# A change to a kernel

A Trainium2 kernel in raw Bass. Each change is traced through the code before it is run; then its result is given, and at the end why.

## The inputs

From the reference program:

~~~python
D_MODEL = 1024
BATCH = 1
SEQ = 512
DEPTH = 1
HEAD_DIM = 64
A_HEADS = 4
IDX_HEADS = 8
IDX_DIM = 32
DSA_TOPK_MAX = 256
B_HEADS = 4
B_KV_HEADS = 2
WINDOW = 128
C_HEADS = 4
MOBA_BLOCK = 256
MOBA_TOPK = 3
MOBA_Q_CHUNK = 64
D_HEADS = 4
Q_BLOCK = 128
N_BRANCH = 4
BRANCH_WIDTH = 4 * HEAD_DIM
PEER_HEADS = 8
N_KEYS = 128
N_EXPERTS = N_KEYS * N_KEYS
PEER_QDIM = 128
PEER_TOPK = 16
PEER_CHUNK = 128
LN_EPS = 1e-5
NEG_INF = -1e30
DEEPNORM_ALPHA = (2 * DEPTH) ** 0.25
DEEPNORM_BETA = (8 * DEPTH) ** -0.25
IN_WIDTHS = (
    A_HEADS * HEAD_DIM, HEAD_DIM, HEAD_DIM,
    IDX_HEADS * IDX_DIM, IDX_DIM, IDX_HEADS,
    B_HEADS * HEAD_DIM, B_KV_HEADS * HEAD_DIM, B_KV_HEADS * HEAD_DIM,
    C_HEADS * HEAD_DIM, C_HEADS * HEAD_DIM, C_HEADS * HEAD_DIM,
    D_HEADS * HEAD_DIM, D_HEADS * HEAD_DIM, D_HEADS * HEAD_DIM,
    N_BRANCH * D_MODEL,
)
IN_COLS = sum(IN_WIDTHS)
V_COLUMN_GROUPS = (2, 8, 11, 14)
kernel_name = 'hybrid_dsa_swa_moba_stickbreak_peer'
def setup_inputs(seed: int = 0) -> dict:
    key = jax.random.key(seed)
    ks = jax.random.split(key, 13)
    nrm = lambda k, shape: jax.random.normal(k, shape, jnp.float32)
    x = nrm(ks[0], (BATCH, SEQ, D_MODEL))
    bounds = np.concatenate([[0], np.cumsum(IN_WIDTHS)])
    col_scale = np.ones((IN_COLS,), np.float32)
    for gi in V_COLUMN_GROUPS:
        col_scale[bounds[gi]:bounds[gi + 1]] = DEEPNORM_BETA
    w_in = nrm(ks[1], (DEPTH, D_MODEL, IN_COLS)) * (D_MODEL ** -0.5) * jnp.asarray(col_scale)
    w_branch = nrm(ks[2], (DEPTH, N_BRANCH, BRANCH_WIDTH, D_MODEL)) * (BRANCH_WIDTH ** -0.5 * DEEPNORM_BETA)
    w_out = nrm(ks[3], (DEPTH, D_MODEL, D_MODEL)) * (D_MODEL ** -0.5 * DEEPNORM_BETA)
    attn_sinks = 0.5 * nrm(ks[4], (DEPTH, B_HEADS))
    ln1_g = 1.0 + 0.02 * nrm(ks[5], (DEPTH, D_MODEL))
    ln1_b = 0.02 * nrm(ks[6], (DEPTH, D_MODEL))
    peer_wq = nrm(ks[7], (DEPTH, D_MODEL, PEER_HEADS * PEER_QDIM)) * (D_MODEL ** -0.5)
    peer_subkeys = nrm(ks[8], (DEPTH, PEER_HEADS, 2, N_KEYS, PEER_QDIM // 2)) * ((PEER_QDIM // 2) ** -0.5)
    peer_u = nrm(ks[9], (DEPTH, N_EXPERTS, D_MODEL)) * (D_MODEL ** -0.5 * DEEPNORM_BETA)
    peer_v = nrm(ks[10], (DEPTH, N_EXPERTS, D_MODEL)) * ((PEER_HEADS * PEER_TOPK) ** -0.5 * DEEPNORM_BETA)
    ln2_g = 1.0 + 0.02 * nrm(ks[11], (DEPTH, D_MODEL))
    ln2_b = 0.02 * nrm(ks[12], (DEPTH, D_MODEL))
    return {'x': x, 'w_in': w_in, 'w_branch': w_branch, 'w_out': w_out, 'attn_sinks': attn_sinks,
            'ln1_g': ln1_g, 'ln1_b': ln1_b, 'peer_wq': peer_wq, 'peer_subkeys': peer_subkeys,
            'peer_u': peer_u, 'peer_v': peer_v, 'ln2_g': ln2_g, 'ln2_b': ln2_b}
def setup_inputs(seed=0):
    import zlib
    import numpy as np
    out = dict(_drawn_inputs(seed))
    spreads = {}
    factors = {'attn_sinks': 8.0,
     'ln1_g': 2.697,
     'ln1_b': 2.731,
     'peer_wq': 4.89,
     'peer_subkeys': 4.872,
     'peer_u': 5.183,
     'peer_v': 4.875,
     'ln2_g': 2.827,
     'ln2_b': 2.887}
    for name, (base, spread) in spreads.items():
        noise = np.random.default_rng([zlib.crc32(name.encode()), seed]).standard_normal(out[name].shape)
        drawn = base * np.exp(spread * noise) if base else spread * noise
        out[name] = jnp.asarray(drawn.astype(out[name].dtype))
    for name, factor in factors.items():
        out[name] = (out[name] * factor).astype(out[name].dtype)
    return out
~~~

## The kernel

This version passes the check below. Parts that the changes do not touch are left out, as marked.

~~~python
import concourse.bass as bass
from concourse import mybir
F32 = mybir.dt.float32
F32R = mybir.dt.float32r
U32 = mybir.dt.uint32
ALU = mybir.AluOpType
ACT = mybir.ActivationFunctionType
P = 128
S = 512
NT = S // P
DM = 1024
KC = DM // P
HD = 64
SCALE = HD ** -0.5
NH = 4
IH, ID = 8, 32
IDX_SCALE = (IH * ID) ** -0.5
TOPK = 128
EH, EK = 8, 16
NK = 128
ALPHA = 2.0 ** 0.25
EPS = 1e-5
BIG = 1.0e30
UNSEEN = -2.0e38
TAKEN = -3.0e38
SLOPES = [2.0 ** (-8.0 * i / 12) for i in range(1, 13)]
N_IDX = 3
N_FIRST = N_IDX + 6
N_FILL = 29
N_ATT = N_FIRST + N_FILL
N_MERGE = 24
U_OUT = N_ATT + N_MERGE
U_WQ = U_OUT + KC
U_EXP = U_WQ + KC
U_VAL = U_EXP + P
U_END = U_VAL + P
RAW = 4
HI_AHEAD = 3
LO_AHEAD = 2
TOK = 32
BANK_EXP = N_ATT + 16
DT = S - P
NB = DT // TOK
N_QUAD = DT // 4
FIRST_UNITS, ROUTE_UNITS, MARK_UNITS = 16, 14, 16
TAIL = FIRST_UNITS + 3 * (ROUTE_UNITS + MARK_UNITS)
MARK_DOTS = 16
TAIL_DOTS = 92
U_SLOTS, V_SLOTS = 5, 6
V_GELU = 20
KEPT = 8
GATE_GROUP, GELU_GROUP = 16, 4
def routed_at(j):
    return FIRST_UNITS + (j - 1) * (ROUTE_UNITS + MARK_UNITS)
def lo_plan():
    plan, pool, dve = {}, 0, 0
    for n in range(U_EXP + LO_AHEAD, U_END):
        k = n - LO_AHEAD - U_EXP
        if k < FIRST_UNITS or (k < TAIL and (k - FIRST_UNITS) % (ROUTE_UNITS + MARK_UNITS) < ROUTE_UNITS):
            pool += 1
            plan[n] = ("pool", pool)
        else:
            dve += 1
            plan[n] = ("dve", dve)
    return plan
def right_by(q):
    return ("dve", q // 4 + 1) if q % 4 == 3 else ("act", q + 1 - (q + 1) // 4)
HEADS = [("C", h) for h in range(NH)] + [("D", h) for h in range(NH)] + \
        [("B", h) for h in range(NH)] + [("A", h) for h in range(NH)]
Y_SLOT = {"A": 0, "B": 2, "C": 4, "D": 6}
SET = {"C": 0, "B": 0, "D": 6, "A": 6}
SLOPE = {"A": SLOPES[0::3], "B": SLOPES[1::3], "C": SLOPES[2::3]}
V_CHUNK = {"A": 0, "C": 1, "D": 3, "B": 5}
UNITS = [("proj", s) for s in (6, 7, 9)] + [("proj", s) for s in range(6)] + \
# ... lines 75 to 78 left out
V_UNITS = {2: (9, 0), 7: (4, 1), 8: (5, 2), 13: (10, 3), 14: (11, 4), 20: (4, 5)}
QK_DONE = {"C": 7, "D": 13, "B": 20, "A": 27}
MERGE = []
# ... lines 82 to 86 left out
Y_SPLIT = {(12, 1): (0, 1), (13, 0): (2,), (13, 1): (3,), (14, 0): (4,), (14, 1): (5,), (15, 0): (6,)}
def keys_of(kind, t):
    return (max(t - 1, 0) * P, (1 if t == 0 else 2) * P) if kind == "B" else (0, (t + 1) * P)
def row_at(kind, t):
    return 2 * P * t if kind == "B" else P * t * (t + 1) // 2
def col_at(kt):
    return S * kt - P * kt * (kt - 1) // 2
# ... lines 94 to 110 left out
def peer_block(nc, xT, x_rows, w_units, u_units, v_rows, u_rows, sinks, ln1_g, ln1_b, subk, ln2_g, ln2_b,
# ... lines 112 to 115 left out
    def at(name, kb, shape, dt=F32):
        return nc.alloc_sbuf_tensor_at(name, shape, dt, offset=base + int(kb * 1024))
# ... lines 118 to 122 left out
    R = 80
# ... lines 124 to 147 left out
    mean_var = small[:, 104:112].rearrange("p (t s) -> p t s", t=4)
    var_eps = small[:, 112:116]
    stdev = small[:, 116:120]
    rstd = small[:, 120:124]
    newton = small[:, 124:128]
    y_hi = [at(f"y_hi{g}", R + kb, [P, S], F32R) for g, kb in enumerate((32, 34, 0, 2, 4, 6, 8, 10))]
    y_lo = [at(f"y_lo{g}", R + kb, [P, S], F32R) for g, kb in enumerate((12, 14, 18, 20, 22, 26, 28, 30))]
    x_tok = at("x_tok", R + 68, [P, NT, DM])
# ... lines 156 to 189 left out
    own = [at(f"own{i}", R + 108 + 4 * i, [P, DM]) for i in range(2)]
# ... lines 191 to 197 left out
    ps = nc.alloc_psum_tensor("ps", [P, 8, S], F32)
    def sem(name):
        return nc.alloc_semaphore(name)
    const_in, kidx_in, xtok_in, ln_in, sk_in, ln2_in, out_done = (sem(n) for n in (
        "const_in", "kidx_in", "xtok_in", "ln_in", "sk_in", "ln2_in", "out_done"))
    x_in = [sem(f"x_in{i}") for i in range(4)]
    raw_in = [sem(f"raw_in{i}") for i in range(RAW)]
    hi_done, lo_done, unit_done, bank_read = (sem(n) for n in ("hi_done", "lo_done", "unit_done", "bank_read"))
# ... lines 206 to 217 left out
    ffn_full, norm2_set, scaled2_set, last_set = (sem(n) for n in ("ffn_full", "norm2_set", "scaled2_set", "last_set"))
    var_set, std_set, h_set, hT_full, hT_hi, hT_lo = (sem(n) for n in (
        "var_set", "std_set", "h_set", "hT_full", "hT_hi", "hT_lo"))
    sk_zero, sk_hi_set, sk_lo_set, q_hi_set, q_lo_set, sub_full, sub_set = (sem(n) for n in (
        "sk_zero", "sk_hi_set", "sk_lo_set", "q_hi_set", "q_lo_set", "sub_full", "sub_set"))
    lo_pool, lo_dve = sem("lo_pool"), sem("lo_dve")
    gelu_out = [sem(f"gelu_out{i}") for i in range(2)]
    route_step, gexp_in, gexp_done, pick_set, pickT_full, pickT_set = (sem(n) for n in (
        "route_step", "gexp_in", "gexp_done", "pick_set", "pickT_full", "pickT_set"))
    match_set, right_act, right_dve, gate_full, gate_read = (sem(n) for n in (
        "match_set", "right_act", "right_dve", "gate_full", "gate_read"))
    stage_out = [sem(f"stage_out{i}") for i in range(2)]
    eid_set, dot_done, own_gelu, fma_done = (sem(n) for n in ("eid_set", "dot_done", "own_gelu", "fma_done"))
    u_in = [sem(f"u_in{i}") for i in range(U_SLOTS)]
    v_in = [sem(f"v_in{i}") for i in range(V_SLOTS)]
    gate_back = [sem(f"gate_back{i}") for i in range(2)]
    gelu_back = [sem(f"gelu_back{i}") for i in range(2)]
    gh_set, gh_hi_set, gh_lo_set, var2_set, std2_set, out_set = (sem(n) for n in (
        "gh_set", "gh_hi_set", "gh_lo_set", "var2_set", "std2_set", "out_set"))
    def wait_lo(engine, n):
        if n < U_EXP + LO_AHEAD:
            engine.wait_ge(lo_done, n + 1)
        else:
            by, count = lo_by[n]
            engine.wait_ge(lo_pool if by == "pool" else lo_dve, count)
    def pair_slot(p):
        return Y_SLOT[HEADS[2 * p][0]] + p % 2
    def branch_bank(c, n):
        return ps[:, (2 + n if c >= NH else (7, 6, 4, 5)[n] if c % 2 else (2, 3, 0, 1)[n]), :]
    def score_bank(s):
        return ps[:, 2 + s % 2, :]
    def softmax_index(u):
        return u if u < 4 else u - 4
    def keys_scored(u, i):
        return 3 - i if HEADS[u][0] == "D" else i
    with nc.Block() as block:
        @block.sync
        def _(sp):
            def load_unit(n, src):
                if n >= RAW:
                    wait_lo(sp, n - RAW)
                sp.dma_start(raw[:, n % RAW, :], src).then_inc(raw_in[n % RAW], 16)
# ... lines 260 to 265 left out
            for n in range(RAW, U_OUT):
                load_unit(n, w_units[n])
                if n == U_OUT - 6:
                    sp.wait_ge(y_lo_set, 8)
                    sp.dma_start(x_tok[:], x_rows.rearrange("(t p) d -> p t d", p=P)).then_inc(xtok_in, 16)
            for n in range(U_OUT, U_OUT + 4):
                load_unit(n, w_units[n])
            sp.wait_ge(unit_done, U_OUT)
            sp.dma_start(ln_g[:], ln1_g.to_broadcast([P, DM])).then_inc(ln_in, 16)
            sp.dma_start(ln_b[:], ln1_b.to_broadcast([P, DM])).then_inc(ln_in, 16)
# ... lines 276 to 281 left out
            def load_gates(g, part):
                if g >= 2:
                    sp.wait_ge(gh_set, GATE_GROUP * (g - 1))
                slot = g % 2
                if g == 0:
# ... lines 287 to 296 left out
            def load_gelu(m):
                sp.wait_ge(gh_set, GELU_GROUP * (m - 1))
                for s in range(2):
                    sp.wait_ge(gelu_out[s], 16 * (2 * m - 2))
                first = GELU_GROUP * m - KEPT
                sp.dma_start(gelu_in[m % 2][:], gelu_d[:, first:first + GELU_GROUP, :])\
                    .then_inc(gelu_back[m % 2], 16)
# ... lines 304 to 312 left out
            for j in range(P):
                load_unit(U_VAL + j, v_rows[:, (j - KEPT) % P, :])
                if j == 5:
                    sp.wait_ge(unit_done, U_VAL)
                    sp.dma_start(ln2_gt[:], ln2_g.to_broadcast([P, DM])).then_inc(ln2_in, 16)
                    sp.dma_start(ln2_bt[:], ln2_b.to_broadcast([P, DM])).then_inc(ln2_in, 16)
                if j % GELU_GROUP == 0 and j >= 8 and j // GELU_GROUP < P // GELU_GROUP:
                    load_gelu(j // GELU_GROUP)
# ... lines 321 to 323 left out
            for t in range(NT):
                if t < NT - 1:
                    sp.wait_ge(out_set, t + 1)
                else:
                    sp.wait_ge(last_set, 1)
                sp.dma_start(out[t * P:(t + 1) * P, :], x_tok[:, t, :]).then_inc(out_done, 16)
            sp.wait_ge(out_done, 16 * NT)
        @block.gpsimd
        def _(pool):
            step = [0]
            def link(ins):
                step[0] += 1
                ins.then_inc(const_step, 1)
                pool.wait_ge(const_step, step[0])
            def select(t, op, fill, base, pattern, mult):
                link(pool.affine_select(out=t, in_=t, compare_op=op, fill=fill, base=base, pattern=pattern,
                                        channel_multiplier=mult))
            def split_lo(n, in_loop=0):
                pool.wait_ge(hi_done, in_loop + n + 1)
                pool.tensor_tensor(w_lo[:, n % RAW, :], raw[:, n % RAW, :], w_hi[:, n % RAW, :].bitcast(F32),
                                   ALU.subtract).then_inc(lo_done, 1)
            def times_g(t, g_tile, norm_sem, done):
                pool.wait_ge(norm_sem, t + 1)
                pool.tensor_tensor(x_tok[:, t, :], x_tok[:, t, :], g_tile[:], ALU.mult).then_inc(done, 1)
            exact = dict(allow_small_or_imprecise_dtypes=True)
            link(pool.memset(ident[:], 0.0))
# ... lines 350 to 369 left out
            for n in range(4, U_EXP + LO_AHEAD):
# ... lines 371 to 377 left out
                if n == U_OUT + 4:
                    pool.wait_ge(unit_done, U_OUT)
                    pool.memset(sk_raw[:], 0.0).then_inc(sk_zero, 1)
                split_lo(n)
            def expert_lo(k):
                n = U_EXP + k + LO_AHEAD
                pool.wait_ge(hi_done, n + 1)
                pool.tensor_tensor(w_lo[:, n % RAW, :], raw[:, n % RAW, :], w_hi[:, n % RAW, :].bitcast(F32),
                                   ALU.subtract).then_inc(lo_pool, 1)
            def get_u(e):
                if e >= U_SLOTS:
                    pool.wait_ge(dot_done, e - U_SLOTS + 1)
                elif e == 3:
                    pool.wait_ge(pick_set, 2)
                pool.indirect_dma_start(
                    out=u_got[e % U_SLOTS][:], out_offset=None, in_=u_rows,
                    in_offset=bass.IndirectOffsetOnAxis(ap=eid[:, e:e + 1], axis=0)).then_inc(u_in[e % U_SLOTS], 16)
            def get_v(e):
                if e >= V_SLOTS:
                    pool.wait_ge(fma_done, e - V_SLOTS + 1)
                pool.indirect_dma_start(
                    out=v_got[e % V_SLOTS][:], out_offset=None, in_=v_rows.rearrange("p a d -> (p a) d"),
                    in_offset=bass.IndirectOffsetOnAxis(ap=eid[:, e:e + 1], axis=0)).then_inc(v_in[e % V_SLOTS], 16)
# ... lines 401 to 417 left out
            for e in range(P):
                get_v(e)
            pool.wait_ge(ln2_in, 32)
            for t in range(NT - 1):
                times_g(t, ln2_gt, norm2_set, scaled2_set)
                pool.wait_ge(scaled2_set, t + 1)
                pool.tensor_tensor(x_tok[:, t, :], x_tok[:, t, :], ln2_bt[:], ALU.add).then_inc(out_set, 1)
        @block.scalar
        def _(act):
            def split_hi(n):
                act.wait_ge(raw_in[n % RAW], 16 * (n // RAW + 1))
                if n >= RAW:
                    act.wait_ge(unit_done, n - RAW + 1)
                act.activation(w_hi[:, n % RAW, :], raw[:, n % RAW, :], ACT.Copy).then_inc(hi_done, 1)
            def projected(n):
                kind, k = UNITS[n]
                act.wait_ge(unit_done, n + 1)
                act.activation(projT[:, k, :] if kind == "proj" else gates[:, k, :], ps[:, n % 2, :], ACT.Copy)\
                    .then_inc(bank_read, 1)
            def v_to_tokens(n):
                i = plan["v", n][0]
                act.wait_ge(tp_full, i + 1)
                act.activation(v_tok[:, V_UNITS[n][1]], ps[:, 4 + i % 2, :].rearrange("p (t c) -> p t c", t=NT),
                               ACT.Copy).then_inc(tp_read_act, 1)
            def relu_scores(first):
                for s in range(first, first + 4):
                    act.wait_ge(score_full, s + 1)
                    if s >= 2:
                        act.wait_ge(idx_added, s - 1)
                    n = (s // IH + 2) * P
                    act.activation(tmp[:, s % 2, :n], score_bank(s)[:, :n], ACT.Relu, scale=IDX_SCALE)\
                        .then_inc(relu_done, 1)
            def exponents(u, half):
                kind, h = HEADS[u]
                if kind != "D":
                    su = softmax_index(u)
                    act.wait_ge(nbias_set, 2 * su + half + 1)
                    for t in (2 * half, 2 * half + 1):
# ... lines 456 to 459 left out
                        if kind == "B":
                            act.activation(esink[:, u % 2, t:t + 1], sink_t[:, h:h + 1], ACT.Exp,
                                           bias=nbias[:, u % 2, t:t + 1]).then_inc(sink_exp, 1)
                else:
                    d = 4 * (u - 4) + 2 * half
# ... lines 465 to 490 left out
            def unit(n):
                if n + HI_AHEAD < U_END:
                    split_hi(n + HI_AHEAD)
                projected(n)
# ... lines 495 to 534 left out
            for k, (kind, c) in enumerate(MERGE):
# ... lines 536 to 538 left out
                if kind == "gate":
                    act.wait_ge(unit_done, n + 1)
                    act.wait_ge(merge_step, 4 * (c // 4 - NH) + 1)
                    act.activation(gates[:, c - 16, :], ps[:, late % 2, :], ACT.Sigmoid).then_inc(bank_read, 1)
# ... lines 543 to 550 left out
            act.activation(sk_hi[:], sk_raw[:], ACT.Copy).then_inc(sk_hi_set, 1)
            def root(t, var_sem, std_sem):
                act.wait_ge(var_sem, t + 1)
                act.activation(stdev[:, t:t + 1], var_eps[:, t:t + 1], ACT.Sqrt).then_inc(std_sem, 1)
            def hT_high(t):
                act.wait_ge(hT_full, t + 1)
                act.activation(tok_hi[:, :, t * P:(t + 1) * P],
                               ps[:, 2 * t:2 * t + 2, :].rearrange("p a (c q) -> p (a c) q", c=4), ACT.Copy)\
                    .then_inc(hT_hi, 1)
# ... lines 560 to 571 left out
            for h in range(EH):
                n = U_WQ + h
                if h >= 1:
                    split_hi(n + HI_AHEAD)
                act.wait_ge(unit_done, n + 1)
                act.activation(q_hi[:, h, :], ps[:, h, :], ACT.Copy).then_inc(q_hi_set, 1)
            for f in range(16):
# ... lines 579 to 581 left out
            def gelu_of(j):
                act.wait_ge(unit_done, U_EXP + j + 1)
                kept = j - (P - KEPT)
                if kept >= 0:
                    to = gelu_in[kept // GELU_GROUP][:, kept % GELU_GROUP, :]
                    act.activation(to, ps[:, j % 2, 0:DT], ACT.Gelu).then_inc(bank_read, 1)
                else:
                    if j >= 2:
                        act.wait_ge(gelu_out[j % 2], 16 * (j // 2))
                    act.activation(gelu_t[:, j % 2, :], ps[:, j % 2, 0:DT], ACT.Gelu).then_inc(bank_read, 1)
                    act.wait_ge(bank_read, BANK_EXP + j + 1)
                    act.dma_start(gelu_d[:, j, :], gelu_t[:, j % 2, :]).then_inc(gelu_out[j % 2], 16)
            def expert_unit(j):
                split_hi(U_EXP + j + HI_AHEAD)
                gelu_of(j)
            def scale_match(q):
                s, quad = q % 4, q % 32
                act.wait_ge(match_set, q + 1)
                for t in range(4):
                    tok = slice(4 * quad + t, 4 * quad + t + 1)
                    ins = act.activation(right[:, s, t, :], match[:, s, t, :], ACT.Copy, scale=g_T[:, tok])
                ins.then_inc(right_act, 1)
            def take_gates(q):
                body, quad = q // 8, q % 8
                act.wait_ge(gate_full, q + 1)
                if quad == 0 and body >= 2:
                    act.wait_ge(stage_out[body % 2], 16 * (body // 2))
                act.activation(stage[body % 2][:, :, 4 * quad:4 * quad + 4],
                               ps[:, 2 + q % 4, :].rearrange("p (t j) -> p j t", t=4), ACT.Copy).then_inc(gate_read, 1)
                if quad == 7:
                    store_gates(body)
            def store_gates(body):
                act.wait_ge(gate_read, 8 * body + 8)
                act.dma_start(gate_d[body].rearrange("p j t -> p (j t)"),
                              stage[body % 2][:].rearrange("p j t -> p (j t)")).then_inc(stage_out[body % 2], 16)
            def gate_exp(b):
                act.wait_ge(gexp_in, b + 1)
                act.activation(pick[:, 2, :], pick[:, 2, :], ACT.Exp).then_inc(gexp_done, 1)
# ... lines 620 to 626 left out
                    if k == 0 and b > 1:
                        take_gates(32 * (b - 1) - 2)
                        take_gates(32 * (b - 1) - 1)
                    if k == ROUTE_UNITS - 3:
                        gate_exp(b)
                for k in range(MARK_UNITS):
                    j, q = routed_at(b) + ROUTE_UNITS + k, 32 * (b - 1) + 2 * k
                    if k > 0:
                        take_gates(q - 2)
                        take_gates(q - 1)
                    split_hi(U_EXP + j + HI_AHEAD)
                    for quad in (q, q + 1):
                        if right_by(quad)[0] == "act":
                            scale_match(quad)
                    gelu_of(j)
            def gh_high(j):
                act.wait_ge(gh_set, j + 1)
                if j >= 4:
                    act.wait_ge(unit_done, U_VAL + j - 3)
                act.activation(gh_hi[:, j % 4, :], gh[:, j % 2, :], ACT.Copy).then_inc(gh_hi_set, 1)
            for j in range(TAIL, P):
                expert_unit(j)
                if j == TAIL:
                    take_gates(N_QUAD - 2)
                    take_gates(N_QUAD - 1)
                if j >= P - 3:
                    gh_high(j - (P - 3))
            for j in range(P):
                if U_VAL + j + HI_AHEAD < U_END:
                    split_hi(U_VAL + j + HI_AHEAD)
                if j + 3 < P:
                    gh_high(j + 3)
                if j == V_GELU:
                    act.wait_ge(dot_done, P)
                    act.activation(h_own[:], h_own[:], ACT.Gelu).then_inc(own_gelu, 1)
            for t in range(NT):
                root(t, var2_set, std2_set)
        @block.vector
        def _(dve):
            step = [0]
            def link(ins):
                step[0] += 1
                ins.then_inc(dve_step, 1)
                dve.wait_ge(dve_step, step[0])
            for c in range(0, KC, 2):
                dve.wait_ge(x_hi, c // 2 + 1)
                dve.tensor_tensor(tok_lo[:, c:c + 2, :], x_raw[:, c:c + 2, :], tok_hi[:, c:c + 2, :].bitcast(F32),
                                  ALU.subtract).then_inc(x_lo, 1)
            dve.wait_ge(const_in, 16)
            link(dve.tensor_scalar(sink8, sink_t, 1.0 / SCALE, None, ALU.mult))
            dve.wait_ge(consts, 1)
            link(dve.tensor_copy(dist_a[:, 0:P], dist[:, S - P:S]))
# ... lines 679 to 693 left out
            def choose_keys(r):
                t = r // (TOPK // 8) + 1
                n, o = (t + 1) * P, row_at("A", t)
                left_over = dist_a[:, o:o + n]
                link(dve.max(top8, left_over))
                link(dve.match_replace(left_over, top8, left_over, TAKEN))
                if r % (TOPK // 8) == TOPK // 8 - 1:
                    link(dve.tensor_scalar(left_over, left_over, 0.5 * (TAKEN + UNSEEN), BIG, ALU.is_gt, ALU.mult))
                    link(dve.tensor_tensor(left_over, left_over, dist[:, S - n:S], ALU.add))
# ... lines 703 to 738 left out
            def scores_end(u, half):
                kind, h = HEADS[u]
                if kind != "D":
# ... lines 742 to 748 left out
                    for t in (2 * half, 2 * half + 1):
                        n, o = keys_of(kind, t)[1], row_at(kind, t)
                        dve.tensor_scalar(row[u % 2][:, o:o + n], row[u % 2][:, o:o + n], rinv[:, u % 2, t:t + 1],
                                          None, ALU.mult).then_inc(probs_set, 1)
                else:
                    d = 4 * (u - 4) + 2 * half
# ... lines 755 to 766 left out
            def weights(u, half):
                if HEADS[u][0] != "D":
                    return
                for i in (2 * half, 2 * half + 1):
                    kt = keys_scored(u, i)
                    o, n = col_at(kt), S - kt * P
                    idx = plan["u", u, i][0]
                    dve.wait_ge(tp_full, idx + 1)
                    dve.tensor_tensor(colw[:, o:o + n], ps[:, 4 + idx % 2, :n], row[2 + u % 2][:, o:o + n],
                                      ALU.add).then_inc(tp_read_dve, 1)
            def store_y(p):
                dve.wait_ge(pv_done, 2 * p + 2)
                dve.tensor_copy(y[:, pair_slot(p), :], ps[:, 6 + p % 2, :]).then_inc(y_set, 1)
            def y_low(p, y_):
                dve.wait_ge(y_hi_set, p + 1)
                dve.tensor_tensor(y_lo[pair_slot(p)][:], y_, y_hi[pair_slot(p)][:].bitcast(F32), ALU.subtract)\
                    .then_inc(y_lo_set, 1)
# ... lines 784 to 803 left out
            for c in range(KC):
                for k, n in enumerate((2, 3, 1, 0)):
                    if k < 3:
                        dve.wait_ge(branch_full, 3 * c + k + 1)
                    else:
                        dve.wait_ge(unit_done, N_ATT + MERGE.index(("branch", c)) + 1)
                    if c < NH:
                        dve.wait_ge(sig_kept, c + 1)
                    else:
                        dve.wait_ge(bank_read, N_ATT + 4 * (c - NH) + n + 1)
                    slot = (4 * c + n) % 16
                    dve.tensor_tensor(prod[n][:], branch_bank(c, n), gates[:, slot, :], ALU.mult).then_inc(dve_step, 1)
                    step[0] += 1
                dve.wait_ge(dve_step, step[0])
                dve.tensor_tensor(prod[0][:], prod[0][:], prod[1][:], ALU.add).then_inc(merge_step, 1)
                dve.wait_ge(merge_step, 4 * c + 1)
                dve.tensor_tensor(prod[2][:], prod[2][:], prod[3][:], ALU.add).then_inc(merge_step, 1)
                dve.wait_ge(merge_step, 4 * c + 2)
                dve.tensor_tensor(prod[0][:], prod[0][:], prod[2][:], ALU.add).then_inc(merge_step, 1)
                dve.wait_ge(merge_step, 4 * c + 3)
                dve.tensor_copy(m_hi[:, c, :], prod[0][:]).then_inc(merge_step, 1)
                dve.wait_ge(merge_step, 4 * c + 4)
                dve.tensor_tensor(m_lo[:, c, :], prod[0][:], m_hi[:, c, :].bitcast(F32), ALU.subtract).then_inc(m_set, 1)
                dve.wait_ge(m_set, c + 1)
            def norm(t, add, var_sem, std_sem, done, meanwhile=lambda: None):
                z, one = x_tok[:, t, :], slice(t, t + 1)
                add(t)
                dve.bn_stats(stats[:, t, 0], x_tok[:, t, 0:S])
                link(dve.bn_stats(stats[:, t, 1], x_tok[:, t, S:DM]))
                link(dve.bn_aggr(mean_var[:, t], stats[:, t]))
                dve.tensor_scalar(var_eps[:, one], mean_var[:, t, 1:2], EPS, None, ALU.add).then_inc(var_sem, 1)
                meanwhile()
                dve.wait_ge(std_sem, t + 1)
                link(dve.reciprocal(rstd[:, one], stdev[:, one]))
                link(dve.scalar_tensor_tensor(newton[:, one], rstd[:, one], var_eps[:, one], rstd[:, one],
                                              ALU.mult, ALU.mult))
                link(dve.tensor_scalar(newton[:, one], newton[:, one], -0.5, 1.5, ALU.mult, ALU.add))
                link(dve.tensor_tensor(rstd[:, one], rstd[:, one], newton[:, one], ALU.mult))
                dve.tensor_scalar(z, z, mean_var[:, t, 0:1], rstd[:, one], ALU.subtract, ALU.mult).then_inc(done, 1)
                if t == NT - 1:
                    dve.wait_ge(done, t + 1)
            def plus_b(t, b_tile, scaled, done):
                dve.wait_ge(scaled, t + 1)
                dve.tensor_tensor(x_tok[:, t, :], x_tok[:, t, :], b_tile[:], ALU.add).then_inc(done, 1)
            def last_tile(g_tile, b_tile, done):
                link(dve.tensor_tensor(x_tok[:, NT - 1, :], x_tok[:, NT - 1, :], g_tile[:], ALU.mult))
                dve.tensor_tensor(x_tok[:, NT - 1, :], x_tok[:, NT - 1, :], b_tile[:], ALU.add).then_inc(done, 1)
            def hT_low(t):
                dve.wait_ge(hT_hi, t + 1)
                dve.tensor_tensor(tok_lo[:, :, t * P:(t + 1) * P],
                                  ps[:, 2 * t:2 * t + 2, :].rearrange("p a (c q) -> p (a c) q", c=4),
                                  tok_hi[:, :, t * P:(t + 1) * P].bitcast(F32), ALU.subtract).then_inc(hT_lo, 1)
            def add_sum(t):
                z = x_tok[:, t, :]
                link(dve.scalar_tensor_tensor(
                    z.rearrange("p (a n) -> p a n", a=2), z.rearrange("p (a n) -> p a n", a=2), ALPHA,
                    ps[:, 2 * t:2 * t + 2, :], ALU.mult, ALU.add))
            def add_mix(t):
                if t < NT - 1:
                    dve.wait_ge(mix_full, t + 1)
                else:
                    dve.wait_ge(unit_done, U_WQ)
                add_sum(t)
            mix = (add_mix, var_set, std_set, norm1_set)
# ... lines 868 to 883 left out
            def settled(ins):
                n_step[0] += 1
                ins.then_inc(route_step, 1)
                dve.wait_ge(route_step, n_step[0])
            def expert_lo(k):
                n = U_EXP + k + LO_AHEAD
                dve.wait_ge(hi_done, n + 1)
                dve.tensor_tensor(w_lo[:, n % RAW, :], raw[:, n % RAW, :], w_hi[:, n % RAW, :].bitcast(F32),
                                  ALU.subtract).then_inc(lo_dve, 1)
            def dot(e):
                dve.wait_ge(u_in[e % U_SLOTS], 16 * (e // U_SLOTS + 1))
                dve.tensor_tensor_reduce(
                    out=u_got[e % U_SLOTS][:], in0=u_got[e % U_SLOTS][:], in1=x_tok[:, 0, :], scale=1.0, scalar=0.0,
                    op0=ALU.mult, op1=ALU.add, accum_out=h_own[:, e:e + 1]).then_inc(dot_done, 1)
            def fma(e):
                dve.wait_ge(v_in[e % V_SLOTS], 16 * (e // V_SLOTS + 1))
                if e < 2:
                    dve.tensor_scalar(own[e][:], v_got[e % V_SLOTS][:], w_own[:, e:e + 1], None, ALU.mult)\
                        .then_inc(fma_done, 1)
                else:
                    dve.wait_ge(fma_done, e - 1)
                    dve.scalar_tensor_tensor(own[e % 2][:], v_got[e % V_SLOTS][:], w_own[:, e:e + 1], own[e % 2][:],
                                             ALU.mult, ALU.add).then_inc(fma_done, 1)
            def route(b):
                halves = [(h, p) for h in range(EH) for p in range(2)]
# ... lines 909 to 970 left out
            def spread_picks(b):
                dve.wait_ge(pickT_full, b)
                if b > 1:
                    dve.wait_ge(gate_full, 32 * (b - 1))
                settled(dve.tensor_copy(i_T[:], ps[:, 6, 0:2 * P].rearrange("p (a t) -> p a t", a=2)))
                dve.tensor_copy(g_T[:], ps[:, 6, 2 * P:3 * P]).then_inc(pickT_set, 1)
                dve.wait_ge(pickT_set, b)
# ... lines 978 to 992 left out
            def times_gelu(j):
                g, m = j // GATE_GROUP, j // GELU_GROUP
                if j >= 2:
                    dve.wait_ge(gh_lo_set, j - 1)
                if j % GATE_GROUP == 0:
                    dve.wait_ge(gate_back[g % 2], 64 * (g // 2 + 1) - (32 if g % 2 == 0 else 0))
                if j < KEPT:
                    dve.wait_ge(bank_read, BANK_EXP + P - KEPT + j + 1)
                elif j % GELU_GROUP == 0:
                    dve.wait_ge(gelu_back[m % 2], 16 * (m // 2))
                dve.tensor_tensor(gh[:, j % 2, :].rearrange("p (b t) -> p b t", b=NB),
                                  gate_in[g % 2][:, :, j % GATE_GROUP, :],
                                  gelu_in[m % 2][:, j % GELU_GROUP, :].rearrange("p (b t) -> p b t", b=NB), ALU.mult)\
                    .then_inc(gh_set, 1)
            def gh_low(j):
                dve.wait_ge(gh_hi_set, j + 1)
                dve.tensor_tensor(gh_lo[:, j % 4, :], gh[:, j % 2, :], gh_hi[:, j % 4, :].bitcast(F32),
                                  ALU.subtract).then_inc(gh_lo_set, 1)
            dots, fmas = [0], [0]
            def dots_to(n):
                while dots[0] < min(n, P):
                    dot(dots[0])
                    dots[0] += 1
            def fmas_to(n):
                while fmas[0] < min(n, P):
                    if fmas[0] == 0:
                        dve.wait_ge(own_gelu, 1)
                        settled(dve.tensor_tensor(w_own[:], g_own[:], h_own[:], ALU.mult))
                    fma(fmas[0])
                    fmas[0] += 1
            route(0)
            for b in range(1, NT):
                route(b)
                expert_lo(routed_at(b) + ROUTE_UNITS)
# ... lines 1027 to 1035 left out
                if j >= P - 3:
                    if j == P - 3:
                        for i in range(2):
                            dve.wait_ge(gelu_out[i], 16 * (P - KEPT) // 2)
                    times_gelu(j - (P - 3))
                dots_to(3 * MARK_DOTS + (TAIL_DOTS - 3 * MARK_DOTS) * (j - TAIL + 1) // (P - TAIL))
                if j >= P - 2:
                    gh_low(j - (P - 2))
            for j in range(P):
                if j + LO_AHEAD < P:
                    expert_lo(P + j)
                if j + 3 < P:
                    times_gelu(j + 3)
                dots_to(TAIL_DOTS + (P - TAIL_DOTS) * (j + 1) // (V_GELU + 1))
                if j > V_GELU + 2:
                    fmas_to(P * (j - V_GELU - 2) // (P - V_GELU - 3))
                if j + 2 < P:
                    gh_low(j + 2)
            fmas_to(P)
            def add_ffn(t):
                if t == 0:
                    z = x_tok[:, 0, :]
                    dve.wait_ge(fma_done, P)
                    link(dve.scalar_tensor_tensor(z, z, ALPHA, own[0][:], ALU.mult, ALU.add))
                    link(dve.tensor_tensor(z, z, own[1][:], ALU.add))
                elif t < NT - 1:
                    dve.wait_ge(ffn_full, t)
                    add_sum(t)
                else:
                    dve.wait_ge(unit_done, U_END)
                    add_sum(t)
            ffn = (add_ffn, var2_set, std2_set, norm2_set)
            dve.wait_ge(ln2_in, 32)
            for t in range(NT):
                norm(t, *ffn)
            last_tile(ln2_gt, ln2_bt, last_set)
        @block.tensor
        def _(pe):
            def three(out_, l_hi, l_lo, r_hi, r_lo, start, stop):
                pe.matmul(out_, l_hi, r_hi, start=start, stop=False)
                pe.matmul(out_, l_hi, r_lo, start=False, stop=False)
                return pe.matmul(out_, l_lo, r_hi, start=False, stop=stop)
            def project(n, bank):
                wait_lo(pe, n)
                s = n % RAW
                tokens = slice(P, S) if n >= U_EXP else slice(0, S)
                to = ps[:, bank, 0:DT] if n >= U_EXP else ps[:, bank, :]
                for c in range(KC):
                    if n == 0 and c % 2 == 0:
                        pe.wait_ge(x_lo, c // 2 + 1)
                    cols = slice(c * P, (c + 1) * P)
                    last = three(to, w_hi[:, s, cols], w_lo[:, s, cols], tok_hi[:, c, tokens], tok_lo[:, c, tokens],
                                 c == 0, c == KC - 1)
                last.then_inc(unit_done, 1)
            def att_unit(n):
                if n >= 2:
                    pe.wait_ge(bank_read, n - 1)
                project(n, n % 2)
            def tp_bank(what):
                i = plan[what][0]
                if i >= 2:
                    by, n = plan[i - 2]
                    pe.wait_ge(tp_read_act if by == "act" else tp_read_dve, n)
                return ps[:, 4 + i % 2, :]
            def v_to_tokens(n):
                bank = tp_bank(("v", n))
                pe.wait_ge(bank_read, n + 1)
                for t in range(NT):
                    last = pe.transpose(bank[:, t * P:(t + 1) * P], projT[:, V_UNITS[n][0], t * P:(t + 1) * P], ident[:])
                last.then_inc(tp_full, 1)
            def score_free(s):
                if s < 2:
                    return
                if s - 2 < 24:
                    pe.wait_ge(relu_done, s - 1)
                else:
                    pe.wait_ge(score_read, s - 2 - 24 + 1)
            def index_scores(first):
                pe.wait_ge(kidx_in, 4 * 16)
                for s in range(first, first + 4):
                    t, h = s // IH + 1, s % IH
                    rows = slice(ID * (h % 4), ID * (h % 4) + ID)
                    score_free(s)
                    pe.matmul(score_bank(s)[:, :(t + 1) * P], projT[rows, 6 + h // 4, t * P:(t + 1) * P],
                              projT[rows, 8, :(t + 1) * P], start=True, stop=True).then_inc(score_full, 1)
            def scores(u, half):
                kind, h = HEADS[u]
# ... lines 1123 to 1129 left out
                for i in (2 * half, 2 * half + 1):
                    s = 24 + 4 * u + i
                    score_free(s)
                    if kind == "D":
                        kt = keys_scored(u, i)
                        pe.matmul(score_bank(s)[:, :S - kt * P], k[:, kt * P:(kt + 1) * P], q[:, kt * P:S],
                                  start=True, stop=True).then_inc(score_full, 1)
                    else:
                        k0, n = keys_of(kind, i)
                        pe.matmul(score_bank(s)[:, :n], q[:, i * P:(i + 1) * P], k[:, k0:k0 + n],
                                  start=True, stop=True).then_inc(score_full, 1)
            def weights(u, half):
                kind, _ = HEADS[u]
# ... lines 1143 to 1182 left out
            def branch(c, b):
# ... lines 1184 to 1196 left out
                for c2 in range(2):
                    g = 2 * b + c2
                    cols = slice(g * P, (g + 1) * P)
                    last = three(branch_bank(c, b), w_hi[:, n % RAW, cols], w_lo[:, n % RAW, cols],
                                 y_hi[g][:], y_lo[g][:], c2 == 0, c2 == 1)
                last.then_inc(unit_done if b == 0 else branch_full, 1)
            for n in range(N_FIRST):
                att_unit(n)
# ... lines 1205 to 1242 left out
            def add_tile(n, t, l_hi, l_lo, start, stop, column):
                s = n % RAW
                tile_ = slice(column * P, (column + 1) * P)
                h = [(ps[:, 2 * t + a, :], w_hi[:, s, a * S:a * S + S], w_lo[:, s, a * S:a * S + S]) for a in range(2)]
                for o, wh, wl in h:
                    pe.matmul(o, l_hi[:, tile_], wh, start=start, stop=False)
                    pe.matmul(o, l_hi[:, tile_], wl, start=False, stop=False)
                for o, wh, wl in h:
                    last = pe.matmul(o, l_lo[:, tile_], wh, start=False, stop=stop)
                return last
            def last_units(first, tiles, ready, operands, full, between, before=0):
                for t in tiles:
                    for k in range(RAW):
# ... lines 1256 to 1260 left out
                        if t == NT - 1:
                            last.then_inc(unit_done, 1)
                        between(t, k)
                    if t < NT - 1:
                        last.then_inc(full, 1)
            def transpose_h(t):
                pe.wait_ge(h_set, t + 1)
                for c in range(KC):
                    last = pe.transpose(ps[:, 2 * t + c // 4, (c % 4) * P:(c % 4 + 1) * P],
                                        x_tok[:, t, c * P:(c + 1) * P], ident[:])
                last.then_inc(hT_full, 1)
            def project_half(n, bank, half):
                if half == 0:
                    pe.wait_ge(lo_done, n + 1)
                tokens = slice(half * S // 2, (half + 1) * S // 2)
                for c in range(KC):
                    cols = slice(c * P, (c + 1) * P)
                    last = three(ps[:, bank, tokens], w_hi[:, n % RAW, cols], w_lo[:, n % RAW, cols],
                                 tok_hi[:, c, tokens], tok_lo[:, c, tokens], c == 0, c == KC - 1)
                if half == 1:
                    last.then_inc(unit_done, 1)
            pe.wait_ge(bank_read, N_ATT + 16)
            for c in range(RAW):
# ... lines 1284 to 1318 left out
            def expert_unit(j):
                if j >= 2:
                    pe.wait_ge(bank_read, BANK_EXP + j - 1)
                project(U_EXP + j, j % 2)
            def turn_picks(b):
                pe.wait_ge(pick_set, b + 1)
                for k in range(3):
                    last = pe.transpose(ps[:, 6, k * P:(k + 1) * P], pick[:, k, :], ident[:])
                last.then_inc(pickT_full, 1)
            def gates_of(q):
                s = q % 4
                by, count = right_by(q)
                pe.wait_ge(right_act if by == "act" else right_dve, count)
                if q >= 4:
                    pe.wait_ge(gate_read, q - 3)
                for t in range(4):
                    last = pe.matmul(ps[:, 2 + q % 4, t * P:(t + 1) * P], left[:, s, t, :], right[:, s, t, :],
                                     start=True, stop=True)
                last.then_inc(gate_full, 1)
# ... lines 1338 to 1350 left out
            def value_unit(j):
                n = U_VAL + j
                wait_lo(pe, n)
                pe.wait_ge(gh_lo_set, j + 1)
                for t in range(1, NT):
                    last = add_tile(n, t, gh_hi[:, j % 4, :], gh_lo[:, j % 4, :], j == 0, False, t - 1)
                last.then_inc(unit_done, 1)
# ... lines 1358 to 1362 left out
def _unit(w):
    return w.reshape(KC, P, P).transpose(1, 0, 2).reshape(P, DM)
def kernel(x, w_in, w_branch, w_out, attn_sinks, ln1_g, ln1_b, peer_wq, peer_subkeys,
# ... lines 1366 to 1376 left out
    def two(n):
        return [w[n][:, :P], w[n][:, P:]]
# ... lines 1379 to 1410 left out
    args = [nc.dram_tensor(k, v.shape, F32, kind="ExternalInput").ap() for k, v in arrays.items()]
    args.append(nc.dram_tensor("gelu_d", (P, P, DT), F32, kind="Internal").ap())
    args.append(nc.dram_tensor("gate_d", (NB, P, P, TOK), F32, kind="Internal").ap())
    args.append(nc.dram_tensor("out", (S, DM), F32, kind="ExternalOutput").ap())
# ... lines 1415 to 1418 left out
~~~

## The check

Each version is built for the chip and then run in the instruction-level simulator with its race detector on. The run must end, and the outputs must be finite and agree with the reference within bounds. A version can fail by a data race, a semaphore race, a deadlock, NaN or inf, wrong values, a read of memory that it has not written, or a refusal by the build. The simulator fills memory that was never written with NaN and refuses most reads of bytes that still belong to an earlier tile.

## Change 1, to the kernel above

~~~diff
--- before.py
+++ after.py
@@ -48,6 +48,7 @@
 TAIL_DOTS = 92
 U_SLOTS, V_SLOTS = 5, 6
 V_GELU = 20
+FMA_END = P - 12
 KEPT = 8
 GATE_GROUP, GELU_GROUP = 16, 4
 def routed_at(j):
@@ -232,8 +233,8 @@
     v_in = [sem(f"v_in{i}") for i in range(V_SLOTS)]
     gate_back = [sem(f"gate_back{i}") for i in range(2)]
     gelu_back = [sem(f"gelu_back{i}") for i in range(2)]
-    gh_set, gh_hi_set, gh_lo_set, var2_set, std2_set, out_set = (sem(n) for n in (
-        "gh_set", "gh_hi_set", "gh_lo_set", "var2_set", "std2_set", "out_set"))
+    gh_set, gh_hi_set, gh_lo_set, var2_set, std2_set, out_set, shift_set = (sem(n) for n in (
+        "gh_set", "gh_hi_set", "gh_lo_set", "var2_set", "std2_set", "out_set", "shift_set"))
     def wait_lo(engine, n):
         if n < U_EXP + LO_AHEAD:
             engine.wait_ge(lo_done, n + 1)
@@ -639,6 +640,11 @@
                         if right_by(quad)[0] == "act":
                             scale_match(quad)
                     gelu_of(j)
+            def finish_norm(t):
+                root(t, var2_set, std2_set)
+                act.wait_ge(shift_set, t + 1)
+                act.activation(x_tok[:, t, :], x_tok[:, t, :], ACT.Identity, scale=rstd[:, t:t + 1],
+                               bias=newton[:, t:t + 1]).then_inc(norm2_set, 1)
             def gh_high(j):
                 act.wait_ge(gh_set, j + 1)
                 if j >= 4:
@@ -659,8 +665,10 @@
                 if j == V_GELU:
                     act.wait_ge(dot_done, P)
                     act.activation(h_own[:], h_own[:], ACT.Gelu).then_inc(own_gelu, 1)
-            for t in range(NT):
-                root(t, var2_set, std2_set)
+                if j == FMA_END + 4:
+                    finish_norm(0)
+            for t in range(1, NT):
+                finish_norm(t)
         @block.vector
         def _(dve):
             step = [0]
@@ -825,7 +833,7 @@
                 dve.wait_ge(merge_step, 4 * c + 4)
                 dve.tensor_tensor(m_lo[:, c, :], prod[0][:], m_hi[:, c, :].bitcast(F32), ALU.subtract).then_inc(m_set, 1)
                 dve.wait_ge(m_set, c + 1)
-            def norm(t, add, var_sem, std_sem, done, meanwhile=lambda: None):
+            def norm(t, add, var_sem, std_sem, done, meanwhile=lambda: None, on_act=False):
                 z, one = x_tok[:, t, :], slice(t, t + 1)
                 add(t)
                 dve.bn_stats(stats[:, t, 0], x_tok[:, t, 0:S])
@@ -835,10 +843,13 @@
                 meanwhile()
                 dve.wait_ge(std_sem, t + 1)
                 link(dve.reciprocal(rstd[:, one], stdev[:, one]))
-                link(dve.scalar_tensor_tensor(newton[:, one], rstd[:, one], var_eps[:, one], rstd[:, one],
-                                              ALU.mult, ALU.mult))
+                link(dve.tensor_scalar(newton[:, one], var_eps[:, one], rstd[:, one], rstd[:, one], ALU.mult, ALU.mult))
                 link(dve.tensor_scalar(newton[:, one], newton[:, one], -0.5, 1.5, ALU.mult, ALU.add))
-                link(dve.tensor_tensor(rstd[:, one], rstd[:, one], newton[:, one], ALU.mult))
+                link(dve.tensor_scalar(rstd[:, one], rstd[:, one], newton[:, one], None, ALU.mult))
+                if on_act:
+                    dve.tensor_scalar(newton[:, one], mean_var[:, t, 0:1], rstd[:, one], -1.0, ALU.mult, ALU.mult)\
+                        .then_inc(shift_set, 1)
+                    return
                 dve.tensor_scalar(z, z, mean_var[:, t, 0:1], rstd[:, one], ALU.subtract, ALU.mult).then_inc(done, 1)
                 if t == NT - 1:
                     dve.wait_ge(done, t + 1)
@@ -1008,6 +1019,21 @@
                 dve.wait_ge(gh_hi_set, j + 1)
                 dve.tensor_tensor(gh_lo[:, j % 4, :], gh[:, j % 2, :], gh_hi[:, j % 4, :].bitcast(F32),
                                   ALU.subtract).then_inc(gh_lo_set, 1)
+            def add_ffn(t):
+                if t == 0:
+                    z = x_tok[:, 0, :]
+                    dve.wait_ge(fma_done, P)
+                    link(dve.scalar_tensor_tensor(z, z, ALPHA, own[0][:], ALU.mult, ALU.add))
+                    link(dve.tensor_tensor(z, z, own[1][:], ALU.add))
+                elif t < NT - 1:
+                    dve.wait_ge(ffn_full, t)
+                    add_sum(t)
+                else:
+                    dve.wait_ge(unit_done, U_END)
+                    add_sum(t)
+            ffn = (add_ffn, var2_set, std2_set, norm2_set)
+            def settle_tile(t):
+                norm(t, *ffn, on_act=True)
             dots, fmas = [0], [0]
             def dots_to(n):
                 while dots[0] < min(n, P):
@@ -1048,26 +1074,16 @@
                     times_gelu(j + 3)
                 dots_to(TAIL_DOTS + (P - TAIL_DOTS) * (j + 1) // (V_GELU + 1))
                 if j > V_GELU + 2:
-                    fmas_to(P * (j - V_GELU - 2) // (P - V_GELU - 3))
+                    fmas_to(P * (j - V_GELU - 2) // (FMA_END - V_GELU - 2))
                 if j + 2 < P:
                     gh_low(j + 2)
+                if j == FMA_END + 1:
+                    dve.wait_ge(ln2_in, 32)
+                    settle_tile(0)
             fmas_to(P)
-            def add_ffn(t):
-                if t == 0:
-                    z = x_tok[:, 0, :]
-                    dve.wait_ge(fma_done, P)
-                    link(dve.scalar_tensor_tensor(z, z, ALPHA, own[0][:], ALU.mult, ALU.add))
-                    link(dve.tensor_tensor(z, z, own[1][:], ALU.add))
-                elif t < NT - 1:
-                    dve.wait_ge(ffn_full, t)
-                    add_sum(t)
-                else:
-                    dve.wait_ge(unit_done, U_END)
-                    add_sum(t)
-            ffn = (add_ffn, var2_set, std2_set, norm2_set)
-            dve.wait_ge(ln2_in, 32)
-            for t in range(NT):
-                norm(t, *ffn)
+            for t in range(1, NT):
+                settle_tile(t)
+            dve.wait_ge(norm2_set, NT)
             last_tile(ln2_gt, ln2_bt, last_set)
         @block.tensor
         def _(pe):
~~~

### Trace

1. The hunks in order.
 - Constants: `FMA_END = P - 12`, so 116.
 - Semaphores: `shift_set` is added.
 - ScalarE: new `finish_norm(t)`, using `root`, `shift_set`, `x_tok`, `rstd`, `newton` and `norm2_set`.
 - ScalarE value loop: `finish_norm(0)` is called at `j == FMA_END + 4`, and tiles 1 to 3 after the loop.
 - VectorE `norm`: an `on_act` argument, two instructions turned into `tensor_scalar`, and an early return that writes `newton` and increments `shift_set`.
 - VectorE: `add_ffn` and `ffn` move up, and `settle_tile` is new.
 - VectorE value loop: the `fmas_to` divisor changes, and `settle_tile(0)` is called at `j == FMA_END + 1`.
 - VectorE tail: tiles 1 to 3, then `dve.wait_ge(norm2_set, NT)` and `last_tile`.

2. New operands.
 - `tensor_scalar(newton, var_eps, rstd, rstd, mult, mult)` takes two `[P, 1]` scalars, both F32. The Trainium skill (VectorE: DVE Perf Modes) asks that two such scalars share a dtype, and they do. The value is var * rstd * rstd, as before.
 - `tensor_scalar(rstd, rstd, newton, None, mult)` gives the same product as the former `tensor_tensor`.
 - The shift is mean * rstd * -1, and `Identity` with `scale=rstd`, `bias=newton` gives z * rstd - mean * rstd, which is the normalised row. Per-partition scale and bias are operands that ACTIVATE takes.

3. Are `rstd` and `newton` settled before ScalarE reads them? The final `rstd` product is inside `link`, which increments `dve_step` and waits on it. The `newton` shift write carries `.then_inc(shift_set, 1)`, and ScalarE has `act.wait_ge(shift_set, t + 1)`. The shift overwrites `newton` only after the linked `rstd` product has read it. Ordered.

4. Does ScalarE write `x_tok[:, t, :]` while VectorE still reads it? The second `bn_stats` is linked, and the first precedes it on VectorE's strict FIFO queue; the linked instructions after them finish before `shift_set` rises. The sums into `x_tok` in `add_ffn` and `add_sum` are linked too. Closed by `shift_set`.

5. Readers of `norm2_set`. It now rises only in `finish_norm`, once per tile. GpSimd's `times_g(t, ln2_gt, norm2_set, scaled2_set)` waits for t + 1, and `last_tile` stands behind `dve.wait_ge(norm2_set, NT)`, that is 4. One engine increments it in tile order, so no count is ambiguous. The mix `norm` calls keep `on_act=False` and `norm1_set`.

6. Are all 128 fmas issued when `settle_tile(0)` comes? At j = 23 the target is 128 * 1 // 94 = 1. At j = 70 it is 128 * 48 // 94 = 65. At j = 116 it is 128 * 94 // 94 = 128, and j = 117 gives 129, capped by `min(n, P)`. `own_gelu` is incremented at ScalarE's j = 20, after `dot_done` reaches P, and VectorE's dots reach 128 at j = 20. So `dve.wait_ge(fma_done, P)` in `add_ffn(0)` can be met. `ln2_in` is filled by SP at its j = 5 once `unit_done` reaches `U_VAL`, so the wait for 32 is met as well.

7. Where do the two engines stand when VectorE enters `settle_tile(0)`? VectorE at j = 117 has run `times_gelu(120)` from `times_gelu(j + 3)`. Three calls, 0 to 2, came at the end of the previous loop, and one per trip since then, each incrementing `gh_set` by 1. So `gh_set` is 121. It has then run `gh_low(119)`, which waits for `gh_hi_set` 120, given by ScalarE's `gh_high(119)` at ScalarE's j = 116. All of that can be met.

8. Inside `settle_tile(0)`, `norm` issues the `var2_set` increment (to 1) and then `dve.wait_ge(std_sem, t + 1)`, which is `std2_set >= 1`. The only increment of `std2_set` is `root(t, var2_set, std2_set)`, now called from `finish_norm`. For t = 0 that stands at ScalarE's `j == FMA_END + 4`, which is j = 120, after that trip's `gh_high(j + 3)`.

9. Can ScalarE get to the end of its j = 120 while VectorE waits in j = 117?
 - ScalarE j = 117: `gh_high(120)` needs `gh_set` >= 121. It has 121 and proceeds. Its `unit_done` wait is `U_VAL + 117`; the PE needs `gh_lo_set` up to 117 for that, and VectorE has issued `gh_low` through 119.
 - ScalarE j = 118: `gh_high(121)` waits for `gh_set` >= 122. That increment comes from `times_gelu(121)`, which VectorE issues at j = 118, after `settle_tile(0)` returns.
 - Only after `gh_high(121)`, `gh_high(122)` and `gh_high(123)` does `finish_norm(0)` follow.
 VectorE therefore waits for `std2_set` from ScalarE's j = 120, and ScalarE waits for `gh_set` 122 from VectorE's j = 118. It is a cycle.

10. Could another instruction break it? `gh_set` is incremented only in `times_gelu`, on VectorE, whose queue is in order. `std2_set` starts at 0 and nothing earlier raises it; the mix pass uses `std_set`. The `meanwhile` argument is the empty default here. `gh_high`, `times_gelu`, `finish_norm` and both value loops are printed whole. So the cycle does not depend on timing.

11. What else stops with it: the PE's `value_unit(120)` needs `gh_lo_set` 121, from `gh_low(120)` at VectorE's j = 118, so the PE stalls. SP stalls behind later units, and GpSimd, in `times_g(0)`, waits for `norm2_set`. No engine is left able to proceed.

12. Ranking. The arithmetic and the new operands hold, and the new ScalarE access to `x_tok` is ordered by `shift_set`. The placement of the two calls is the fault: a lead of three units in `gh_high(j + 3)` does not fit a ScalarE call three trips later than the VectorE call that needs it. The forecast is a deadlock in the value loop, on every schedule, before any output is stored.

Verdict before the run: it deadlocks (chance of passing: 3 in 100).

### Result

The version deadlocked.

~~~text
DeadlockException: Deadlock detected!
simulate(): machine quiescent with 23 timeline(s) still parked — deadlock:
  core 0 I-18670: parked on SemWait { wait: SyncWait { sync_type: semaphore, id: 169, ant_name: Some("lo_dve"), wait_mode: sem_ge_imm, wait_value: Some(189), wait_reg: None }, receive_overhead_ns: 12 }
  core 0 I-2371: parked on SemWait { wait: SyncWait { sync_type: semaphore, id: 152, ant_name: Some("norm2_set"), wait_mode: sem_ge_imm, wait_value: Some(1), wait_reg: None }, receive_overhead_ns: 35 }
  core 0 I-5522: parked on SemWait { wait: SyncWait { sync_type: semaphore, id: 204, ant_name: Some("gh_set"), wait_mode: sem_ge_imm, wait_value: Some(122), wait_reg: None }, receive_overhead_ns: 4 }
  core 0 I-9266: parked on SemWait { wait: SyncWait { sync_type: semaphore, id: 208, ant_name: Some("std2_set"), wait_mode: sem_ge_imm, wait_value: Some(1), wait_reg: None }, receive_overhead_ns: 7 }
[cut]
~~~

## Trying a fix

Step 9 found the cycle: `std2_set` 1 (I-9266) is VectorE's wait in `settle_tile(0)`, `gh_set` 122 (I-5522) ScalarE's in `gh_high(121)`. The root must precede `gh_high(121)`; calling `finish_norm(0)` at `FMA_END + 1` keeps VectorE's early tile. The message is cut.

~~~diff
--- before.py
+++ after.py
@@ -666,5 +666,5 @@
                     act.wait_ge(dot_done, P)
                     act.activation(h_own[:], h_own[:], ACT.Gelu).then_inc(own_gelu, 1)
-                if j == FMA_END + 4:
+                if j == FMA_END + 1:
                     finish_norm(0)
             for t in range(1, NT):
~~~

At j = 117 ScalarE has run `gh_high(120)`, which needs `gh_set` only up to 121. VectorE enters the tile needing nothing of ScalarE beyond `gh_high(119)` and `hi_done` for unit `U_VAL + 119`, both from ScalarE's j = 116. `finish_norm(0)` then gets `var2_set` and `shift_set` without any later ScalarE work. The remaining risk is a race or a value error that the deadlock hid in the new ScalarE normalisation or the tail; `shift_set` and `norm2_set` appear to order it. Chance of passing: 89 in 100.

The patched version passed the check.

The run confirms that the cycle is gone and that the operands and `shift_set` order pass in the simulator; the patched version was not run on a chip. The patch cures the fault. "The root must precede `gh_high(121)`" is too strong: `settle_tile(0)` at VectorE's `FMA_END + 4` would also break the cycle, since `times_gelu(123)` precedes it.

## Why change 1 failed

The rule is that a wait inside an in-order engine's loop can be met only if the partner reaches its increment without needing anything the waiting engine issues later. It comes from the semaphore waits in the code. Before the change, all of tile 0's normalisation stood after the value loop on both engines, so no `times_gelu` call was left behind it.

A chip would hang too (not run): the code's semaphore cycle holds on every schedule, and the Trainium skill (Debugging Trainium Hangs) names unsatisfiable waits as a cause of hangs.

The trace in hindsight. The forecast was right, and by the real cause. Steps 7, 8 and 9 decided it, and they hold. Recounted, `gh_set` is 3 + 118 = 121.

Step 11 names the PE's second wait. `value_unit(120)` calls `wait_lo` before it waits for `gh_lo_set`, so the PE stops first at `lo_dve` 189, which `expert_lo(P + 118)` in VectorE's trip 118 would give. Step 6's targets recount: 128 // 94 = 1, 6144 // 94 = 65, 128 at trip 116.

The result agrees with step 10, that nothing else raises `std2_set`, and with GpSimd's stall in step 11. That the patched version passes supports steps 2 to 5 on the operands and ordering in the simulator. The two waits of the cycle and both value loops stand in printed lines.

To carry over. When a two-engine handshake is moved into software-pipelined loops on both engines, check which trip each side stands in: with a lead of three, a partner call placed later than the waiting trip can sit behind a wait that only the parked engine can satisfy.
